# A change to a kernel

A Trainium2 kernel in Tile for eight cores. Each change is traced through the code before it is run; then its result is given, and at the end why.

## The inputs

From the reference program:

~~~python
D_MODEL = 1024
BATCH = 1
SEQ = 2048
DEPTH = 1
MIX_WIDTH = 2 * D_MODEL
CHUNK = 128
GMLP_WIDTH = MIX_WIDTH // 2
GMLP_HEADS = 8
GMLP_HEAD_DIM = GMLP_WIDTH // GMLP_HEADS
SSD_WIDTH = MIX_WIDTH - GMLP_WIDTH
SSD_HEAD_DIM = 64
SSD_HEADS = SSD_WIDTH // SSD_HEAD_DIM
SSD_GROUPS = 4
HEADS_PER_GROUP = SSD_HEADS // SSD_GROUPS
D_STATE = 128
CONV_WIDTH = 4
CONV_DIM = SSD_WIDTH + 2 * SSD_GROUPS * D_STATE
IN_COLS = 3 * GMLP_WIDTH + SSD_WIDTH + CONV_DIM + SSD_HEADS
SPLITS = (GMLP_WIDTH, 2 * GMLP_WIDTH, 3 * GMLP_WIDTH,
          3 * GMLP_WIDTH + SSD_WIDTH, 3 * GMLP_WIDTH + SSD_WIDTH + CONV_DIM)
EPS = 1e-6
DT_MIN = 1e-3
DT_MAX = 1e-1
kernel_name = "hymba_gmlp_ssd_hybrid"
_first_inputs = setup_float32
_narrow_inputs = setup_float32
~~~

The reference program's inputs, by name, type and shape, before any split over the cores:

~~~text
x: bfloat16 [1, 2048, 1024]
pre_norm_w: bfloat16 [1, 1024]
w_in: bfloat16 [1, 1024, 6160]
gmlp_v_norm_w: bfloat16 [1, 1024]
gmlp_v_norm_b: bfloat16 [1, 1024]
gmlp_ws: bfloat16 [1, 8, 128, 128]
gmlp_bs: bfloat16 [1, 8, 128]
gmlp_norm_w: bfloat16 [1, 1024]
conv_w: bfloat16 [1, 4, 2048]
conv_b: bfloat16 [1, 2048]
dt_bias: bfloat16 [1, 16]
a_log: bfloat16 [1, 16]
d_skip: bfloat16 [1, 16]
ssd_norm_w: bfloat16 [1, 1024]
w_out: bfloat16 [1, 2048, 1024]
post_norm_w: bfloat16 [1, 1024]
~~~

## The kernel

This version passes the check below.

~~~python
import numpy as np
from concourse import mybir
import concourse.bass as bass
from concourse.libnrt import PhysicalAddress, logical_to_physical_core_id
from concourse.kernels.custom_comms.operand import get_peer_info
A = mybir.AluOpType
AF = mybir.ActivationFunctionType
BF = mybir.dt.bfloat16
F32 = mybir.dt.float32
X = mybir.AxisListType.X
P = 128
D = 1024
NCORE = 8
TOK = 256
HALO = 3
GROUP = [list(range(8))]
C_U, C_V, C_ZG, C_Z, C_X, C_DT = 0, 1024, 2048, 3072, 4096, 6144
EPS = 1e-6
def input_shard_spec():
    return {}
def core_address(arm, logical):
    return PhysicalAddress.from_phys(logical_to_physical_core_id(logical, arm.node_id_4), node_id=arm.node_id_4)
def peer(arm, src, dst):
    return get_peer_info(core_address(arm, src), core_address(arm, dst))
def kernel(tc, ins, outs):
    nc = tc.nc
    v, s, g, pe, sp = nc.vector, nc.scalar, nc.gpsimd, nc.tensor, nc.sync
    out = outs[0]
    x = ins["x"][0]
    w_in = ins["w_in"][0].rearrange("(k p) c -> p k c", p=P)
    w_out = ins["w_out"][0].rearrange("(k p) c -> p k c", p=P)
    from contextlib import ExitStack
    with ExitStack() as es:
        cst = es.enter_context(tc.sbuf_pool(name="cst", bufs=1))
        wp = es.enter_context(tc.sbuf_pool(name="wp", bufs=1))
        wk = es.enter_context(tc.sbuf_pool(name="wk", bufs=2))
        pA = es.enter_context(tc.psum_pool(name="pA", bufs=8))
        def bank(dtype=F32):
            return pA.tile([P, 512 if dtype == F32 else 1024], dtype, name="bank", tag="bank")
        def t2k(name):
            return wk.tile([P, 1024], BF, name=name, tag="t2k", bufs=6)
        ET = mybir.EngineType
        es1 = ExitStack()
        def wtile(name, slot=None):
            return wp.tile([P, 8, 1024], BF, name=name, tag=slot or name)
        def wpart(t, c0, lo, hi, ks=(0, 8), e=sp):
            e.dma_start(out=t[:, ks[0]:ks[1], lo:hi], in_=w_in[:, ks[0]:ks[1], c0 + lo:c0 + hi])
        w_bc, w_xs = wtile("w_bc"), wtile("w_xs")
        wpart(w_bc, C_X + 1024, 0, 512, (0, 1), s)
        s.preload_act_table_set("natural_log_exp_and_others")
        pid = sp.partition_id()
        apid = s.partition_id()
        xt = cst.tile([P, 2, D], BF, name="xt")
        NH = HALO * 8
        xh = cst.tile([NH, P], BF, name="xh")
        hm = cst.tile([NH, NH + 1], F32, name="hm")
        mask_np = np.ones((8, NH, NH + 1), np.float32)
        mask_np[:, :, :NH] = np.kron(np.eye(HALO), np.ones((8, 8)))
        mask_np[0, :, NH] = 0.0
        htab = nc.inline_tensor(mask_np)
        for lo in (0, 512):
            sp.dma_start(out=xt[:, 0, lo:lo + 512], in_=x[bass.ds(pid * TOK, P), lo:lo + 512])
        sp.dma_start(out=xt[:, 1, :], in_=x[bass.ds(pid * TOK + P, P), :])
        s.dma_start(out=xh[:], in_=x[bass.ds((apid * TOK + 2048 - HALO) % 2048, HALO), :].rearrange("t (k p) -> (t k) p", p=P))
        s.dma_start(out=hm[:], in_=htab[bass.ds(apid, 1), :, :].rearrange("a p o -> (a p) o"))
        rows = cst.tile([P, P], BF, name="rows")
        g.dma_start(out=rows[80:88, :], in_=ins["pre_norm_w"][0].rearrange("(j p) -> j p", p=P))
        g.dma_start(out=rows[0:64, :], in_=ins["conv_w"][0].rearrange("k (j p) -> (k j) p", p=P))
        g.dma_start(out=rows[88:96, :], in_=ins["gmlp_bs"][0])
        g.dma_start(out=rows[64:80, :], in_=ins["conv_b"][0].rearrange("(j p) -> j p", p=P))
        def wload(name, c0, slot=None):
            t = wtile(name, slot)
            for lo in (0, 512):
                wpart(t, c0, lo, lo + 512)
            return t
        def brow(nm):
            t = cst.tile([P, 1024], BF, name="b_" + nm)
            return t, sp.dma_start(out=t[:], in_=ins[nm].broadcast_to([P, 1024]))
        wdt = cst.tile([P, 8, 16], BF, name="wdt")
        sm = cst.tile([P, 3, 16], BF, name="sm")
        for ks in ((1, 3), (3, 5), (5, 8)):
            wpart(w_bc, C_X + 1024, 0, 512, ks)
        sp.dma_start(out=wdt[:], in_=w_in[:, :, C_DT:C_DT + 16])
        for i, nm in enumerate(("dt_bias", "a_log", "d_skip")):
            sp.dma_start(out=sm[:, i, :], in_=ins[nm].broadcast_to([P, 16]))
        for ks in ((0, 2), (2, 5), (5, 8)):
            wpart(w_xs, C_X, 0, 512, ks)
        wpart(w_xs, C_X, 512, 1024)
        wpart(w_bc, C_X + 1024, 512, 1024)
        w_v = wload("w_v", C_V)
        wsr = cst.tile([P, 8, P], BF, name="wsr")
        sp.dma_start(out=wsr[:], in_=ins["gmlp_ws"][0].rearrange("h t s -> t h s"))
        vw, _ = brow("gmlp_v_norm_w")
        vb, _ = brow("gmlp_v_norm_b")
        w_z = wload("w_z", C_Z, "w_bc")
        w_zg = wload("w_zg", C_ZG)
        w_u = wload("w_u", C_U)
        def late_loads(trigger):
            wo = [None, None]
            rows_ = []
            loads = []
            for nm in ("ssd_norm_w", "gmlp_norm_w", "post_norm_w"):
                t, d = brow(nm)
                rows_.append(t)
                loads.append(d)
            for hf in (1, 0):
                wo[hf] = wtile(f"wo{hf}", ("w_v", "w_xs")[hf])
                for i in range(2):
                    loads.append(sp.dma_start(out=wo[hf][:, 4 * i:4 * i + 4, :], in_=w_out[:, 8 * hf + 4 * i:8 * hf + 4 * i + 4, :]))
            tc.add_manual_dep(loads[0].ins, trigger.ins.name, mybir.DependencyInfo(mybir.DependencyClass.Sync, mybir.DependencyReason.DATA))
            return rows_, wo
        onesb = cst.tile([P, P], BF, name="onesb")
        ident = cst.tile([P, P], BF, name="ident")
        ones = cst.tile([P, P], F32, name="ones")
        U = cst.tile([P, P], F32, name="U")
        Ub = cst.tile([P, P], BF, name="Ub")
        Ls = cst.tile([P, P], F32, name="Ls")
        Lsb = cst.tile([P, P], BF, name="Lsb")
        nhalf = cst.tile([P, 1], F32, name="nhalf")
        epsc = cst.tile([P, 1], F32, name="epsc")
        Ux = wp.tile([P, P, 16], BF, name="Ux", tag="Ux")
        cT = cst.tile([P, 96], F32, name="cT")
        cTb = cst.tile([P, 88], BF, name="cTb")
        hT = cst.tile([P, 8, HALO + TOK], BF, name="hT")
        ssq = cst.tile([P, 4], F32, name="ssq")
        rst = cst.tile([P, 4], F32, name="rst")
        diag = cst.tile([P, 2, P], BF, name="diag")
        diagh = cst.tile([HALO * 8, HALO * 8], BF, name="diagh")
        sm32 = cst.tile([P, 3, 16], F32, name="sm32")
        aneg = cst.tile([P, 16], F32, name="aneg")
        dtr = cst.tile([P, 2, 16], F32, name="dtr")
        dta = cst.tile([P, 2, 16], F32, name="dta")
        dt = cst.tile([P, 2, 16], F32, name="dt")
        da = cst.tile([P, 2, 16], F32, name="da")
        dab = cst.tile([P, 2, 16], BF, name="dab")
        xbc = cst.tile([P, 16, TOK], BF, name="xbc")
        ex = cst.tile([P, 3, 2, 16], F32, name="ex")
        fdt = cst.tile([P, 2, 16], BF, name="fdt")
        fde = cst.tile([P, 2, 16], F32, name="fde")
        fdeb = cst.tile([P, 2, 16], BF, name="fdeb")
        fdc = cst.tile([P, 16], BF, name="fdc")
        dcore = cst.tile([P, 16], F32, name="dcore")
        dec = cst.tile([P, 2, 16, P], BF, name="dec")
        vn = cst.tile([P, 2, 1024], BF, name="vn")
        Bt = cst.tile([P, 2, 512], BF, name="Bt")
        xdt = cst.tile([P, 2, 1024], BF, name="xdt")
        xde = cst.tile([P, 2, 1024], BF, name="xde")
        xdc = wp.tile([P, 1024], BF, name="xdc", tag="xdc")
        send = cst.tile([P, 8, 132], BF, name="send")
        got = cst.tile([P, 8, 132], BF, name="got")
        back = cst.tile([P, 8, P], BF, name="back")
        sinit = cst.tile([P, 8, P], BF, name="sinit")
        sinit1 = cst.tile([P, 8, P], BF, name="sinit1")
        sz = cst.tile([P, 2, 1024], BF, name="sz")
        sg = cst.tile([P, 2, 1024], BF, name="sg")
        ypre = cst.tile([P, 2, 1024], BF, name="ypre")
        wsT = cst.tile([P, 8, P], BF, name="wsT")
        yT = wp.tile([P, 2, 16, P], BF, name="yT", tag="yT")
        M = dec
        ug = sg
        sinf = [sinit[:].rearrange("p r f -> p (r f)"), sinit1[:].rearrange("p r f -> p (r f)")]
        def hc(k, c):
            return hT[:, k, HALO + c * P:HALO + (c + 1) * P]
        def tok(j, c):
            return xbc[:, j, c * P:(c + 1) * P]
        def per_head(ap, n=16):
            return ap.rearrange("p (h d) -> p h d", h=n)
        def hb(fac, n=16):
            return fac.unsqueeze(2).broadcast_to([P, n, 64])
        def half(n):
            return slice(n * 512, (n + 1) * 512)
        def rstd(dst, src, n):
            s.activation(dst, src, AF.Ln, bias=epsc[:dst.shape[0], :], scale=1.0 / n)
            s.activation(dst, dst, AF.Exp, scale=-0.5)
        es.enter_context(tc.manual_schedule(engines={ET.PE, ET.Activation, ET.DVE, ET.Pool, ET.SP}))
        wsrc = t2k("wsrc")
        v.memset(wsrc[:, 0:512], 0.0)
        v.memset(epsc[:], EPS)
        v.memset(ssq[:], 0.0)
        v.memset(ones[:], 1.0)
        v.memset(nhalf[:], -0.5)
        g.memset(onesb[:], 1.0)
        def select(dst, src, pattern, op, cm):
            g.affine_select(out=dst, in_=src, pattern=pattern, compare_op=op, fill=0.0, base=0, channel_multiplier=cm)
        select(ident[:], onesb[:], [[1, P]], A.is_equal, -1)
        select(Lsb[:], onesb[:], [[-1, P]], A.is_gt, 1)
        select(Ub[:], onesb[:], [[1, P]], A.is_ge, -1)
        select(U[:], ones[:], [[1, P]], A.is_ge, -1)
        select(Ls[:], ones[:], [[-1, P]], A.is_gt, 1)
        cc = es1.enter_context(tc.collective(replica_groups=GROUP, shared_outs=[got[:], sinit[:]], sems=2))
        wps = bank()
        def warm(n, cols=512):
            for _ in range(n):
                pe.matmul(wps[:, 0:cols], lhsT=wsrc[:, 0:128], rhs=wsrc[:, 0:cols], start=True, stop=True)
        def xmm(ps, wt, m, lo, hi):
            for k in range(8):
                pe.matmul(ps[:, lo:hi], lhsT=wt[:, k, m * P:(m + 1) * P], rhs=hT[:, k, lo:hi], start=k == 0, stop=k == 7)
        def xmm4(pss, wt, lo, hi, ks):
            for k in ks:
                for m, ps in enumerate(pss):
                    pe.matmul(ps[:, lo:hi], lhsT=wt[:, k, m * P:(m + 1) * P], rhs=hT[:, k, lo:hi], start=k == 0, stop=k == 7)
        def h_diag(c):
            v.tensor_scalar(out=diag[:, c], in0=ident[:], scalar1=rst[:, c:c + 1], scalar2=None, op0=A.mult)
        def h_t(c):
            res = [bank(), bank()]
            for k in range(8):
                pe.matmul(res[k // 4][:, (k % 4) * P:(k % 4 + 1) * P], lhsT=xt[:, c, k * P:(k + 1) * P], rhs=diag[:, c], start=True, stop=True)
            return res
        def h_evac(c, pss, groups):
            for lo, hi in groups:
                v.tensor_tensor(out=hT[:, lo:hi, HALO + c * P:HALO + (c + 1) * P],
                                in0=pss[lo // 4][:, lo % 4 * P:(lo % 4 + hi - lo) * P].rearrange("p (k t) -> p k t", t=P),
                                in1=cTb[:, 80 + lo:80 + hi].unsqueeze(2).broadcast_to([P, hi - lo, P]), op=A.mult)
        junk0, junk1 = t2k("junk"), t2k("junk")
        warm(9)
        cps = bank(BF)
        pe.transpose(cps[:, 0:96], rows[:96, :], ident[:96, :96])
        s.activation(junk0[:, 0:512], xt[:, 0, 0:512], AF.Square, scale=1.0 / 32, accum_out=ssq[:, 0:1])
        v.scalar_tensor_tensor(out=junk0[:, 512:1024], in0=xt[:, 0, 512:1024], scalar=1.0 / D, in1=xt[:, 0, 512:1024], op0=A.mult, op1=A.mult, accum_out=ssq[:, 3:4])
        g.tensor_scalar(out=rst[:, 3:4], in0=ssq[:, 0:1], scalar1=EPS, scalar2=None, op0=A.add)
        s.activation(junk1[:NH, 0:P], xh[:], AF.Square, accum_out=ssq[:NH, 2:3])
        hps = bank()
        pe.matmul(hps[:NH, 0:1], lhsT=hm[:, 0:NH], rhs=ssq[:NH, 2:3], start=True, stop=True)
        s.activation(rst[:, 0:1], ssq[:, 3:4], AF.Ln, bias=rst[:, 3:4])
        s.activation(rst[:, 0:1], rst[:, 0:1], AF.Exp, scale=-0.5)
        rstd(rst[:NH, 2:3], hps[:NH, 0:1], D)
        s.activation(junk1[:], xt[:, 1, :], AF.Square, scale=1.0 / 32, accum_out=ssq[:, 1:2])
        v.tensor_copy(cT[:], cps[:, 0:96])
        v.tensor_copy(cTb[:], cps[:, 0:88])
        h_diag(0)
        p0 = h_t(0)
        v.tensor_scalar(out=diagh[:], in0=ident[:NH, :NH], scalar1=rst[:NH, 2:3], scalar2=hm[:, NH:NH + 1], op0=A.mult, op1=A.mult)
        ph = bank()
        pe.matmul(ph[:, 0:NH], lhsT=xh[:], rhs=diagh[:], start=True, stop=True)
        h_evac(0, p0, ((0, 2),))
        v.tensor_tensor(out=hT[:, :, 0:HALO], in0=ph[:, 0:NH].rearrange("p (t k) -> p k t", k=8),
                        in1=cTb[:, 80:88].unsqueeze(2).broadcast_to([P, 8, HALO]), op=A.mult)
        h_evac(0, p0, ((2, 4), (4, 6), (6, 8)))
        rstd(rst[:, 1:2], ssq[:, 1:2], 1)
        select(Ux[:], onesb[:, 0:16].unsqueeze(1).broadcast_to([P, P, 16]), [[1, P], [0, 16]], A.is_ge, -1)
        h_diag(1)
        psB = [bank() for _ in range(4)]
        xmm4(psB, w_bc, 0, HALO + P, range(4))
        p1 = h_t(1)
        h_evac(1, p1, ((0, 4),))
        for k in range(4, 8):
            s.activation(hc(k, 1), p1[1][:, (k - 4) * P:(k - 3) * P], AF.Copy, scale=cT[:, 80 + k:81 + k])
        xmm4(psB, w_bc, 0, HALO + P, range(4, 8))
        dps = bank()
        for c in range(2):
            for k in range(8):
                pe.matmul(dps[:, c * 16:(c + 1) * 16], lhsT=hc(k, c), rhs=wdt[:, k, :], start=k == 0, stop=k == 7)
        v.tensor_copy(sm32[:], sm[:])
        s.activation(aneg[:], sm32[:, 1, :], AF.Exp)
        v.tensor_tensor(out=dtr[:], in0=dps[:, 0:32].rearrange("p (c h) -> p c h", c=2),
                        in1=sm32[:, 0, :].unsqueeze(1).broadcast_to([P, 2, 16]), op=A.add)
        v.scalar_tensor_tensor(out=dta[:], in0=dtr[:], scalar=-1.0, in1=dtr[:], op0=A.mult, op1=A.max)
        s.activation(dta[:], dta[:], AF.Exp, scale=-1.0)
        s.activation(dta[:], dta[:], AF.Ln, bias=1.0)
        v.scalar_tensor_tensor(out=dt[:], in0=dtr[:], scalar=0.0, in1=dta[:], op0=A.max, op1=A.add)
        v.scalar_tensor_tensor(out=da[:], in0=dt[:], scalar=-1.0, in1=aneg[:].unsqueeze(1).broadcast_to([P, 2, 16]), op0=A.mult, op1=A.mult)
        v.tensor_copy(dab[:], da[:])
        g.tensor_copy(fdt[:], dt[:])
        sr = []
        for c in range(2):
            r_ = wk.tile([P, P, 16], BF, name="sr")
            v.tensor_tensor(out=r_[:], in0=Ux[:], in1=dab[:, c].unsqueeze(1).broadcast_to([P, P, 16]), op=A.mult)
            sr.append(r_)
        def xraw4(wt):
            raw = wk.tile([P, HALO + TOK, 4], BF, name="raw", bufs=3)
            pss = [bank() for _ in range(4)]
            xmm4(pss, wt, 0, HALO + TOK, range(8))
            for i, ps in enumerate(pss):
                s.activation(raw[:, :, i], ps[:, 0:HALO + TOK], AF.Copy)
            return raw
        def xraw(wt, m0, first=None):
            raw = wk.tile([P, HALO + TOK, 4], BF, name="raw", bufs=3)
            for i in range(4):
                ps = first[i] if first else bank()
                xmm(ps, wt, m0 + i, HALO + P if first else 0, HALO + TOK)
                s.activation(raw[:, :, i], ps[:, 0:HALO + TOK], AF.Copy)
            return raw
        def conv(raw, j0):
            parts = []
            for k in range(4):
                tap = cTb[:, k * 16 + j0:k * 16 + j0 + 4].unsqueeze(1).broadcast_to([P, TOK, 4])
                tmp = t2k("tmp")
                v.tensor_tensor(out=tmp[:].rearrange("p (t i) -> p t i", i=4), in0=raw[:, k:k + TOK, :], in1=tap, op=A.mult)
                parts.append(tmp)
                if k == 2:
                    v.tensor_tensor(out=parts[0][:], in0=parts[0][:], in1=parts[1][:], op=A.add)
            v.tensor_tensor(out=parts[2][:], in0=parts[2][:], in1=parts[3][:], op=A.add)
            v.tensor_tensor(out=parts[0][:], in0=parts[0][:], in1=parts[2][:], op=A.add)
            return parts[0][:].rearrange("p (t i) -> p t i", i=4)
        def silus(acc, j0):
            for i in range(4):
                s.activation(xbc[:, j0 + i, :], acc[:, :, i], AF.Silu, bias=cT[:, 64 + j0 + i:65 + j0 + i])
        def segs(c):
            for q in range(4):
                ps = bank()
                pe.matmul(ps[:], lhsT=Lsb[:], rhs=sr[c][:, 32 * q:32 * q + 32, :].rearrange("p l h -> p (l h)"), start=True, stop=True)
                s.activation(dec[:, c, :, 32 * q:32 * q + 32], ps[:].rearrange("p (l h) -> p h l", h=16), AF.Exp)
        def proj(wt, c, only=None):
            res = []
            for n in range(2) if only is None else (only,):
                ps = bank()
                for k in range(8):
                    pe.matmul(ps[:], lhsT=hc(k, c), rhs=wt[:, k, half(n)], start=k == 0, stop=k == 7)
                res.append(ps)
            return res
        def v_stats(ps):
            st = wk.tile([P, 2, 6], F32, name="st")
            for n in range(2):
                v.bn_stats(st[:, n, :], ps[n][:])
            mv = wk.tile([P, 2], F32, name="mv")
            v.bn_aggr(mv[:], st[:].rearrange("p a b -> p (a b)"))
            r = wk.tile([P, 1], F32, name="r")
            v.tensor_scalar(out=r[:], in0=mv[:, 1:2], scalar1=EPS, scalar2=None, op0=A.add)
            g.tensor_tensor(out=r[:], in0=r[:], in1=nhalf[:, 0:1], op=A.pow)
            return mv, r
        def v_norm(c, ps, mv, r):
            nm = wk.tile([P, 1], F32, name="nm")
            v.scalar_tensor_tensor(out=nm[:], in0=mv[:, 0:1], scalar=-1.0, in1=r[:], op0=A.mult, op1=A.mult)
            for n in range(2):
                s.activation(vn[:, c, half(n)], ps[n][:], AF.Identity, bias=nm[:], scale=r[:])
        def v_scale(c):
            g.tensor_tensor(out=vn[:, c, :], in0=vn[:, c, :], in1=vw[:], op=A.mult)
        def v_bias(c):
            v.tensor_tensor(out=vn[:, c, :], in0=vn[:, c, :], in1=vb[:], op=A.add)
        def gate(dst, wt, c):
            for n, ps in enumerate(proj(wt, c)):
                s.activation(dst[:, c, half(n)], ps[:], AF.Silu)
        def b_tok(c):
            ps = bank(BF)
            for q in range(4):
                pe.transpose(ps[:, q * P:(q + 1) * P], tok(8 + q, c), ident[:])
            s.activation(Bt[:, c, :], ps[:, 0:512], AF.Copy)
        def cb_mm(c):
            ps = bank()
            for q in range(4):
                pe.matmul(ps[:, q * P:(q + 1) * P], lhsT=tok(8 + q, c), rhs=tok(12 + q, c), start=True, stop=True)
            return ps
        def cb_m(c, ps):
            cb = wk.tile([P, 4, P], BF, name="cb")
            v.tensor_tensor(out=cb[:], in0=ps[:].rearrange("p (q l) -> p q l", q=4), in1=Ub[:].unsqueeze(1).broadcast_to([P, 4, P]), op=A.mult)
            for q in range(4):
                v.tensor_tensor(out=M[:, c, 4 * q:4 * q + 4, :], in0=dec[:, c, 4 * q:4 * q + 4, :],
                                in1=cb[:, q].unsqueeze(1).broadcast_to([P, 4, P]), op=A.mult)
        def x_tr(c):
            ps = bank(BF)
            for j in range(8):
                pe.transpose(ps[:, j * P:(j + 1) * P], tok(j, c), ident[:])
            return ps
        def x_copy(ps):
            xk = t2k("xk")
            s.activation(xk[:], ps[:], AF.Copy)
            return xk
        def x_fac(e, dst, src, fac):
            e.tensor_tensor(out=per_head(dst), in0=per_head(src), in1=hb(fac), op=A.mult)
        def state():
            for n in range(2):
                ps = bank()
                for q in (2 * n, 2 * n + 1):
                    cols = slice(q * 256, (q + 1) * 256)
                    lc = slice((q % 2) * 256, (q % 2 + 1) * 256)
                    pe.matmul(ps[:, lc], lhsT=Bt[:, 0, q * P:(q + 1) * P], rhs=xdc[:, cols], start=True, stop=False)
                    pe.matmul(ps[:, lc], lhsT=Bt[:, 1, q * P:(q + 1) * P], rhs=xde[:, 1, cols], start=False, stop=True)
                s.activation(send[:, 4 * n:4 * n + 4, 0:128], ps[:].rearrange("p (r f) -> p r f", r=4), AF.Copy)
        def ydiag(c):
            for n in range(2):
                ps = bank()
                for h in range(8 * n, 8 * n + 8):
                    hl = h - 8 * n
                    pe.matmul(ps[:, hl * 64:(hl + 1) * 64], lhsT=M[:, c, h, :], rhs=xdt[:, c, h * 64:(h + 1) * 64], start=True, stop=True)
                s.activation(ypre[:, c, half(n)], ps[:], AF.Copy)
        def local_state():
            S0 = wp.tile([P, 1024], BF, name="S0", tag="xdc")
            for n in range(2):
                ps = bank()
                for q in (2 * n, 2 * n + 1):
                    lc = slice((q % 2) * 256, (q % 2 + 1) * 256)
                    pe.matmul(ps[:, lc], lhsT=Bt[:, 0, q * P:(q + 1) * P], rhs=xde[:, 0, q * 256:(q + 1) * 256], start=True, stop=True)
                s.activation(S0[:, half(n)], ps[:], AF.Copy)
            return S0
        def ws_tr():
            ps = bank(BF)
            for h in range(8):
                pe.transpose(ps[:, h * P:(h + 1) * P], wsr[:, h, :], ident[:])
            return ps
        def scan():
            pre = wk.tile([P, 8, P], F32, name="pre", tag="sr")
            dj = got[:, :, 128:132].bitcast(F32)
            v.memset(pre[:, 0, :], 0.0)
            for j in range(7):
                for e in range(2):
                    hh = slice(e * 64, (e + 1) * 64)
                    v.scalar_tensor_tensor(out=pre[:, j + 1, hh], in0=pre[:, j, hh], scalar=dj[:, j, e:e + 1], in1=got[:, j, hh], op0=A.mult, op1=A.add)
            v.tensor_copy(back[:], pre[:])
        def to_yT(ysrc, c, j0, parts=1):
            ps = bank(BF)
            for j in range(8):
                pe.transpose(ps[:, j * P:(j + 1) * P], ysrc[:, j * P:(j + 1) * P], ident[:])
            w = 8 // parts
            for i in range(0, 8, w):
                s.activation(yT[:, c, j0 + i:j0 + i + w, :].rearrange("p j t -> p (j t)"), ps[:, i * P:(i + w) * P], AF.Copy)
        def norm_stat(y, ng):
            w = 1024 // ng
            junk = t2k("junk")
            ss = wk.tile([P, 8], F32, name="ss", bufs=4)
            for h in range(ng):
                hh = slice(h * w, (h + 1) * w)
                s.activation(junk[:, hh], y[:, hh], AF.Square, accum_out=ss[:, h:h + 1])
            rstd(ss[:, 0:ng], ss[:, 0:ng], w)
            return ss
        def norm_w(y, wrow, e=g):
            yw = t2k("yw")
            e.tensor_tensor(out=yw[:], in0=y[:], in1=wrow[:], op=A.mult)
            return yw
        def norm_apply(yw, ss, ng):
            w = 1024 // ng
            for h in range(ng):
                hh = slice(h * w, (h + 1) * w)
                v.tensor_scalar(out=yw[:, hh], in0=yw[:, hh], scalar1=ss[:, h:h + 1], scalar2=None, op0=A.mult)
        def yoff(c):
            res = []
            for n in range(2):
                ps = bank()
                for q in (2 * n, 2 * n + 1):
                    lc = slice((q % 2) * 256, (q % 2 + 1) * 256)
                    pe.matmul(ps[:, lc], lhsT=tok(12 + q, c), rhs=sinf[c][:, q * 256:(q + 1) * 256], start=True, stop=True)
                res.append(ps)
            return res
        def ssd(c, pss):
            y = t2k("y")
            for n, ps in enumerate(pss):
                v.tensor_tensor(out=per_head(y[:, half(n)], 8), in0=per_head(ps[:], 8), in1=hb(ex[:, 1, c, 8 * n:8 * n + 8], 8), op=A.mult)
            v.tensor_tensor(out=y[:], in0=y[:], in1=ypre[:, c, :], op=A.add)
            v.tensor_tensor(out=y[:], in0=y[:], in1=sz[:, c, :], op=A.mult)
            return y
        def u_gate(c, pss):
            for n, ps in enumerate(pss):
                v.tensor_tensor(out=ug[:, c, half(n)], in0=ps[:], in1=sg[:, c, half(n)], op=A.mult)
        def spat(c):
            res = []
            for n in range(2):
                ps = bank()
                for h in range(4 * n, 4 * n + 4):
                    hl = h - 4 * n
                    pe.matmul(ps[:, hl * P:(hl + 1) * P], lhsT=wsT[:, h, :], rhs=vn[:, c, h * P:(h + 1) * P], start=True, stop=True)
                res.append(ps)
            return res
        def gmlp(c, pss):
            y = t2k("y")
            for n, ps in enumerate(pss):
                for h in range(4 * n, 4 * n + 4):
                    hh = slice(h * P, (h + 1) * P)
                    hl = h - 4 * n
                    v.scalar_tensor_tensor(out=y[:, hh], in0=ps[:, hl * P:(hl + 1) * P], scalar=cT[:, 88 + h:89 + h], in1=ug[:, c, hh], op0=A.add, op1=A.mult)
            return y
        def spans(acc):
            return [slice(0, 512), slice(512, 1024)] if len(acc) == 2 else [slice(0, 512), slice(512, 896), slice(896, 1024)]
        def outproj(c, hf, acc, only=None, ks=range(8)):
            for n in range(len(acc)) if only is None else only:
                sl = spans(acc)[n]
                for k in ks:
                    pe.matmul(acc[n][:, 0:sl.stop - sl.start], lhsT=yT[:, c, 8 * hf + k, :], rhs=wo[hf][:, k, sl], start=hf == 1 and k == 0, stop=hf == 0 and k == 7)
        def finish(c, acc, pieces):
            t = t2k("t")
            junk = t2k("junk")
            so = wk.tile([P, 3], F32, name="so")
            o = t2k("o")
            last = len(acc) - 1
            for n, (a_, sl) in enumerate(zip(acc, spans(acc))):
                a_ = a_[:, 0:sl.stop - sl.start]
                s.activation(junk[:, sl], a_, AF.Square, scale=1.0 / 32, accum_out=so[:, n:n + 1])
                if n == 0:
                    g.tensor_scalar(out=so[:, 0:1], in0=so[:, 0:1], scalar1=EPS, scalar2=None, op0=A.add)
                elif n < last:
                    g.tensor_tensor(out=so[:, 0:1], in0=so[:, n:n + 1], in1=so[:, 0:1], op=A.add)
                v.tensor_tensor(out=t[:, sl], in0=a_, in1=pw[:, sl], op=A.mult)
            rs = so[:, last:last + 1]
            s.activation(rs, rs, AF.Ln, bias=so[:, 0:1])
            s.activation(rs, rs, AF.Exp, scale=-0.5)
            orow = out[0].rearrange("(r c p) f -> c p r f", c=2, p=P)[c]
            w = 1024 // pieces
            cols = [slice(n * w, (n + 1) * w) for n in range(pieces)]
            for sl in cols:
                v.scalar_tensor_tensor(out=o[:, sl], in0=t[:, sl], scalar=rs, in1=xt[:, c, sl], op0=A.mult, op1=A.add)
            for sl in (half(0), half(1)):
                (sp, s)[c].dma_start(out=orow[:, 0, sl], in_=o[:, sl])
            base = (0, 4)[c]
            for arm in tc.SwitchCoreId([ET.Pool, ET.SP]):
                r = arm.logical % 8
                if r == 0:
                    if c == 0:
                        fc.wait_entry_barrier(synchronizes=[e[:] for e in evt])
                    near, far = (sum(peer(arm, arm.logical + k, arm.logical).peer_dma_mask.bit_count() for k in ks) for ks in (range(1, 4), range(4, 8)))
                    for n, sl in enumerate(cols):
                        for q, (lo, hi) in enumerate(((0, 3), (3, 7))):
                            dst = every(c, sl)[:, lo:hi]
                            fc.wait_inc(fc.sems[base + 2 * n + q], (near, far)[q], acquire=[dst])
                            sp.dma_start(out=orow[:, 1 + lo:1 + hi, sl], in_=dst)
                else:
                    to = peer(arm, arm.logical, arm.logical - r)
                    for n, sl in enumerate(cols):
                        fc.remote_dma(every(c, sl)[:, r - 1], o[:, sl], remote_sem=fc.sems[base + 2 * n + int(r > 3)],
                                      pid=to.peer_pid, routing_id=to.peer_routing_id, dma_engine_mask=to.peer_dma_mask)
        rawB = xraw(w_bc, 0, psB)
        rawX0 = xraw4(w_xs)
        lps = bank()
        daf = da[:].rearrange("p c h -> p (c h)")
        pe.matmul(lps[:, 0:32], lhsT=Ls[:], rhs=daf, start=True, stop=True)
        pe.matmul(lps[:, 32:64], lhsT=U[:], rhs=daf, start=True, stop=True)
        pe.matmul(lps[:, 64:96], lhsT=ones[:], rhs=daf, start=True, stop=True)
        s.activation(ex[:].rearrange("p a c h -> p (a c h)"), lps[:, 0:96], AF.Exp)
        segs(0)
        aB = conv(rawB, 8)
        segs(1)
        v.tensor_tensor(out=fde[:], in0=dt[:], in1=ex[:, 0], op=A.mult)
        v.tensor_copy(fdeb[:], fde[:])
        v.tensor_tensor(out=fdc[:], in0=fde[:, 0], in1=ex[:, 2, 1], op=A.mult)
        g.tensor_tensor(out=dcore[:], in0=ex[:, 2, 0], in1=ex[:, 2, 1], op=A.mult)
        g.tensor_copy(send[:, :, 128:132].bitcast(F32), dcore[:].rearrange("p (r e) -> p r e", e=2))
        aX0 = conv(rawX0, 0)
        rawX1 = xraw(w_xs, 4)
        silus(aB, 8)
        rawC = xraw(w_bc, 4)
        silus(aX0, 0)
        aX1 = conv(rawX1, 4)
        silus(aX1, 4)
        b_tok(0)
        b_tok(1)
        pv0 = proj(w_v, 0)
        px1 = x_tr(1)
        px0 = x_tr(0)
        mv0 = v_stats(pv0)
        x_fac(v, xde[:, 1, :], px1[:], fdeb[:, 1])
        x_fac(v, xdc[:], px0[:], fdc[:])
        v_norm(0, pv0, *mv0)
        v_scale(0)
        xk0 = x_copy(px0)
        xk1 = x_copy(px1)
        aC = conv(rawC, 12)
        silus(aC, 12)
        pv1 = proj(w_v, 1)
        state()
        x_fac(g, xdt[:, 0, :], xk0[:], fdt[:, 0])
        mv1 = v_stats(pv1)
        v_norm(1, pv1, *mv1)
        inc = cc.remote_dma_broadcast_einops(got[:], send[:], remote_sem=cc.sems[0], rearrange="R p S f -> S p R f")
        cc.wait_inc(cc.sems[0], inc, acquire=[got[:]])
        gate(sz, w_z, 0)
        pc0 = cb_mm(0)
        pc1 = cb_mm(1)
        cb_m(0, pc0)
        scan()
        x_fac(g, xdt[:, 1, :], xk1[:], fdt[:, 1])
        x_fac(g, xde[:, 0, :], xk0[:], fdeb[:, 0])
        inc = cc.remote_dma_broadcast_einops(sinit[:], back[:], remote_sem=cc.sems[1], rearrange="R p S f -> S p R f")
        (sw, gw, pw), wo = late_loads(cc.last_trigger)
        cc.wait_inc(cc.sems[1], inc, acquire=[sinit[:]])
        es1.close()
        cb_m(1, pc1)
        pw_ = ws_tr()
        v.tensor_tensor(out=wsT[:], in0=pw_[:].rearrange("p (h t) -> p h t", h=8), in1=Ub[:].unsqueeze(1).broadcast_to([P, 8, P]), op=A.mult)
        gate(sz, w_z, 1)
        v_scale(1)
        v_bias(0)
        ydiag(0)
        xD = wp.tile([P, 2, 1024], BF, name="xD", tag="Ux")
        x_fac(g, xD[:, 0, :], xk0[:], sm[:, 2, :])
        x_fac(g, xD[:, 1, :], xk1[:], sm[:, 2, :])
        gate(sg, w_zg, 0)
        S0 = local_state()
        ydiag(1)
        for c in range(2):
            g.tensor_tensor(out=ypre[:, c, :], in0=ypre[:, c, :], in1=xD[:, c, :], op=A.add)
        gate(sg, w_zg, 1)
        v_bias(1)
        v.tensor_tensor(out=per_head(sinf[1]), in0=per_head(sinf[0]), in1=hb(ex[:, 2, 0]), op=A.mult)
        v.tensor_tensor(out=sinf[1], in0=sinf[1], in1=S0[:], op=A.add)
        s.preload_act_table_set("natural_log_exp_and_others")
        po0 = yoff(0)
        po1 = yoff(1)
        pu0 = proj(w_u, 0)
        y0 = ssd(0, po0)
        s0 = norm_stat(y0, 4)
        w0 = norm_w(y0, sw)
        y1 = ssd(1, po1)
        norm_apply(w0, s0, 4)
        u_gate(0, pu0)
        w1 = norm_w(y1, sw)
        s1 = norm_stat(y1, 4)
        psp0 = spat(0)
        g0 = gmlp(0, psp0)
        pu1 = proj(w_u, 1, 0)
        norm_apply(w1, s1, 4)
        to_yT(w0, 0, 8)
        pu1 += proj(w_u, 1, 1)
        evt = [wp.tile([P, 7 * 1024], BF, name=f"every{c}", tag=("w_zg", "w_u")[c]) for c in range(2)]
        def every(c, sl):
            w = sl.stop - sl.start
            return evt[c][:, 7 * sl.start:7 * sl.stop].rearrange("p (r f) -> p r f", f=w)
        fc = es.enter_context(tc.collective(replica_groups=GROUP, shared_outs=[e[:] for e in evt], sems=12))
        sg0 = norm_stat(g0, 8)
        wg0 = norm_w(g0, gw)
        u_gate(1, pu1)
        norm_apply(wg0, sg0, 8)
        acc0 = [bank(), bank()]
        outproj(0, 1, acc0, (0,))
        to_yT(w1, 1, 8)
        outproj(0, 1, acc0, (1,), range(6))
        to_yT(wg0, 0, 0, 2)
        outproj(0, 1, acc0, (1,), range(6, 8))
        psp1 = spat(1)
        g1 = gmlp(1, psp1)
        sg1 = norm_stat(g1, 8)
        wg1 = norm_w(g1, gw)
        norm_apply(wg1, sg1, 8)
        outproj(0, 0, acc0)
        acc1 = [bank() for _ in range(3)]
        outproj(1, 1, acc1, (0,))
        finish(0, acc0, 2)
        to_yT(wg1, 1, 0)
        outproj(1, 1, acc1, (1, 2))
        outproj(1, 0, acc1)
        finish(1, acc1, 4)
~~~

## The check

Each version is built for the chip and then run in the instruction-level simulator with its race detector on. The run must end, and the outputs must be finite and agree with the reference within bounds. A version can fail by a data race, a semaphore race, a deadlock, NaN or inf, wrong values, a read of memory that it has not written, or a refusal by the build. The simulator fills memory that was never written with NaN and refuses most reads of bytes that still belong to an earlier tile. Tile gives a tile its slot at its first write; tiles of one tag take their slots in the order in which the code first writes them, while other ready work may be reordered; a deadlock over slots is found when the kernel is built.

## Change 1, to the kernel above

~~~diff
--- before.py
+++ after.py
@@ -111,10 +111,7 @@
             return rows_, wo
         onesb = cst.tile([P, P], BF, name="onesb")
         ident = cst.tile([P, P], BF, name="ident")
-        ones = cst.tile([P, P], F32, name="ones")
-        U = cst.tile([P, P], F32, name="U")
         Ub = cst.tile([P, P], BF, name="Ub")
-        Ls = cst.tile([P, P], F32, name="Ls")
         Lsb = cst.tile([P, P], BF, name="Lsb")
         nhalf = cst.tile([P, 1], F32, name="nhalf")
         epsc = cst.tile([P, 1], F32, name="epsc")
@@ -133,6 +130,7 @@
         dt = cst.tile([P, 2, 16], F32, name="dt")
         da = cst.tile([P, 2, 16], F32, name="da")
         dab = cst.tile([P, 2, 16], BF, name="dab")
+        dal = cst.tile([P, 2, 16], BF, name="dal")
         xbc = cst.tile([P, 16, TOK], BF, name="xbc")
         ex = cst.tile([P, 3, 2, 16], F32, name="ex")
         fdt = cst.tile([P, 2, 16], BF, name="fdt")
@@ -177,7 +175,6 @@
         v.memset(wsrc[:, 0:512], 0.0)
         v.memset(epsc[:], EPS)
         v.memset(ssq[:], 0.0)
-        v.memset(ones[:], 1.0)
         v.memset(nhalf[:], -0.5)
         g.memset(onesb[:], 1.0)
         def select(dst, src, pattern, op, cm):
@@ -185,8 +182,6 @@
         select(ident[:], onesb[:], [[1, P]], A.is_equal, -1)
         select(Lsb[:], onesb[:], [[-1, P]], A.is_gt, 1)
         select(Ub[:], onesb[:], [[1, P]], A.is_ge, -1)
-        select(U[:], ones[:], [[1, P]], A.is_ge, -1)
-        select(Ls[:], ones[:], [[-1, P]], A.is_gt, 1)
         cc = es1.enter_context(tc.collective(replica_groups=GROUP, shared_outs=[got[:], sinit[:]], sems=2))
         wps = bank()
         def warm(n, cols=512):
@@ -235,17 +230,18 @@
         h_evac(0, p0, ((0, 2),))
         v.tensor_tensor(out=hT[:, :, 0:HALO], in0=ph[:, 0:NH].rearrange("p (t k) -> p k t", k=8),
                         in1=cTb[:, 80:88].unsqueeze(2).broadcast_to([P, 8, HALO]), op=A.mult)
-        h_evac(0, p0, ((2, 4), (4, 6), (6, 8)))
+        h_evac(0, p0, ((2, 4), (4, 6)))
         rstd(rst[:, 1:2], ssq[:, 1:2], 1)
         select(Ux[:], onesb[:, 0:16].unsqueeze(1).broadcast_to([P, P, 16]), [[1, P], [0, 16]], A.is_ge, -1)
         h_diag(1)
+        h_evac(0, p0, ((6, 8),))
         psB = [bank() for _ in range(4)]
-        xmm4(psB, w_bc, 0, HALO + P, range(4))
+        xmm4(psB, w_bc, 0, HALO + P, range(5))
         p1 = h_t(1)
         h_evac(1, p1, ((0, 4),))
         for k in range(4, 8):
             s.activation(hc(k, 1), p1[1][:, (k - 4) * P:(k - 3) * P], AF.Copy, scale=cT[:, 80 + k:81 + k])
-        xmm4(psB, w_bc, 0, HALO + P, range(4, 8))
+        xmm4(psB, w_bc, 0, HALO + P, range(5, 8))
         dps = bank()
         for c in range(2):
             for k in range(8):
@@ -260,6 +256,7 @@
         v.scalar_tensor_tensor(out=dt[:], in0=dtr[:], scalar=0.0, in1=dta[:], op0=A.max, op1=A.add)
         v.scalar_tensor_tensor(out=da[:], in0=dt[:], scalar=-1.0, in1=aneg[:].unsqueeze(1).broadcast_to([P, 2, 16]), op0=A.mult, op1=A.mult)
         v.tensor_copy(dab[:], da[:])
+        v.tensor_tensor(out=dal[:], in0=da[:], in1=dab[:], op=A.subtract)
         g.tensor_copy(fdt[:], dt[:])
         sr = []
         for c in range(2):
@@ -389,7 +386,8 @@
             return ps
         def scan():
             pre = wk.tile([P, 8, P], F32, name="pre", tag="sr")
-            dj = got[:, :, 128:132].bitcast(F32)
+            dj = wk.tile([P, 8, 2], F32, name="dj")
+            v.tensor_tensor(out=dj[:], in0=got[:, :, 128:130], in1=got[:, :, 130:132], op=A.add)
             v.memset(pre[:, 0, :], 0.0)
             for j in range(7):
                 for e in range(2):
@@ -458,13 +456,13 @@
                     v.scalar_tensor_tensor(out=y[:, hh], in0=ps[:, hl * P:(hl + 1) * P], scalar=cT[:, 88 + h:89 + h], in1=ug[:, c, hh], op0=A.add, op1=A.mult)
             return y
         def spans(acc):
-            return [slice(0, 512), slice(512, 1024)] if len(acc) == 2 else [slice(0, 512), slice(512, 896), slice(896, 1024)]
+            return [slice(0, 512), slice(512, 896), slice(896, 1024)]
         def outproj(c, hf, acc, only=None, ks=range(8)):
             for n in range(len(acc)) if only is None else only:
                 sl = spans(acc)[n]
                 for k in ks:
                     pe.matmul(acc[n][:, 0:sl.stop - sl.start], lhsT=yT[:, c, 8 * hf + k, :], rhs=wo[hf][:, k, sl], start=hf == 1 and k == 0, stop=hf == 0 and k == 7)
-        def finish(c, acc, pieces):
+        def finish_a(c, acc, between=None):
             t = t2k("t")
             junk = t2k("junk")
             so = wk.tile([P, 3], F32, name="so")
@@ -478,9 +476,13 @@
                 elif n < last:
                     g.tensor_tensor(out=so[:, 0:1], in0=so[:, n:n + 1], in1=so[:, 0:1], op=A.add)
                 v.tensor_tensor(out=t[:, sl], in0=a_, in1=pw[:, sl], op=A.mult)
+                if n == 0 and between:
+                    between()
             rs = so[:, last:last + 1]
             s.activation(rs, rs, AF.Ln, bias=so[:, 0:1])
             s.activation(rs, rs, AF.Exp, scale=-0.5)
+            return t, o, rs
+        def finish_b(c, t, o, rs, pieces):
             orow = out[0].rearrange("(r c p) f -> c p r f", c=2, p=P)[c]
             w = 1024 // pieces
             cols = [slice(n * w, (n + 1) * w) for n in range(pieces)]
@@ -508,10 +510,9 @@
         rawB = xraw(w_bc, 0, psB)
         rawX0 = xraw4(w_xs)
         lps = bank()
-        daf = da[:].rearrange("p c h -> p (c h)")
-        pe.matmul(lps[:, 0:32], lhsT=Ls[:], rhs=daf, start=True, stop=True)
-        pe.matmul(lps[:, 32:64], lhsT=U[:], rhs=daf, start=True, stop=True)
-        pe.matmul(lps[:, 64:96], lhsT=ones[:], rhs=daf, start=True, stop=True)
+        for i, lt in enumerate((Lsb, Ub, onesb)):
+            for part in (dab, dal):
+                pe.matmul(lps[:, 32 * i:32 * i + 32], lhsT=lt[:], rhs=part[:].rearrange("p c h -> p (c h)"), start=part is dab, stop=part is dal)
         s.activation(ex[:].rearrange("p a c h -> p (a c h)"), lps[:, 0:96], AF.Exp)
         segs(0)
         aB = conv(rawB, 8)
@@ -520,7 +521,9 @@
         v.tensor_copy(fdeb[:], fde[:])
         v.tensor_tensor(out=fdc[:], in0=fde[:, 0], in1=ex[:, 2, 1], op=A.mult)
         g.tensor_tensor(out=dcore[:], in0=ex[:, 2, 0], in1=ex[:, 2, 1], op=A.mult)
-        g.tensor_copy(send[:, :, 128:132].bitcast(F32), dcore[:].rearrange("p (r e) -> p r e", e=2))
+        dc2 = dcore[:].rearrange("p (r e) -> p r e", e=2)
+        g.tensor_copy(send[:, :, 128:130], dc2)
+        g.tensor_tensor(out=send[:, :, 130:132], in0=dc2, in1=send[:, :, 128:130], op=A.subtract)
         aX0 = conv(rawX0, 0)
         rawX1 = xraw(w_xs, 4)
         silus(aB, 8)
@@ -606,22 +609,22 @@
         wg0 = norm_w(g0, gw)
         u_gate(1, pu1)
         norm_apply(wg0, sg0, 8)
-        acc0 = [bank(), bank()]
+        acc0 = [bank() for _ in range(3)]
         outproj(0, 1, acc0, (0,))
         to_yT(w1, 1, 8)
-        outproj(0, 1, acc0, (1,), range(6))
+        outproj(0, 1, acc0, (1,))
         to_yT(wg0, 0, 0, 2)
-        outproj(0, 1, acc0, (1,), range(6, 8))
+        outproj(0, 1, acc0, (2,))
         psp1 = spat(1)
         g1 = gmlp(1, psp1)
         sg1 = norm_stat(g1, 8)
-        wg1 = norm_w(g1, gw)
-        norm_apply(wg1, sg1, 8)
+        wg1 = norm_w(g1, gw, v)
         outproj(0, 0, acc0)
         acc1 = [bank() for _ in range(3)]
         outproj(1, 1, acc1, (0,))
-        finish(0, acc0, 2)
+        fin0 = finish_a(0, acc0, lambda: norm_apply(wg1, sg1, 8))
         to_yT(wg1, 1, 0)
+        finish_b(0, *fin0, 2)
         outproj(1, 1, acc1, (1, 2))
         outproj(1, 0, acc1)
-        finish(1, acc1, 4)
+        finish_b(1, *finish_a(1, acc1), 4)
~~~

### Trace

1. Hunks in order.
- Constants: `ones`, `U`, `Ls` (F32 [128,128]) leave `cst`; `dal` (BF [128,2,16]) enters.
- The `ones` memset on DVE and two selects on Pool go.
- `h_evac(0, p0, ((6, 8),))` moves behind `h_diag(1)`; the k split of `psB` becomes 5+3.
- `dal` is computed on DVE.
- `scan`: `dj` becomes a `wk` tile, hi plus lo from `got`.
- `spans` always gives three pieces; `finish` splits into `finish_a` and `finish_b`.
- `lps`: six bf16 matmuls in place of three fp32 ones.
- `send` columns 128..131 now hold bf16 hi and lo.
- Tail: `acc0` takes three banks, `norm_w(g1)` moves to DVE, `norm_apply(wg1)` runs inside `finish_a(0)`.

2. Removed names. `U[:]`, `Ls[:]` and `ones[:]` were read only by the two deleted selects and the three `lps` matmuls. `Ux` and `onesb` are other tiles. No dangling reference remains. Space shrinks by 1536 bytes per partition against 64 for `dal` and 128 for two `dj` slots.

3. Evacuation order. Does any matmul now read `hT` early? The first `xmm4` runs k=0..4 over columns 0..130. k=4 comes from group (4,6), written before it, and the halo columns 0..2 are written for all eight k. k=5..7 run after `h_t(1)`; k=6,7 depend on group (6,8), which is earlier in DVE order than anything that waits on PE's second part. DVE order is evac (2,4), (4,6), `h_diag(1)`, evac (6,8). `h_diag(1)` needs `rst[:,1]`, made by ACT from `xt` alone. No cycle starts here.

4. Banks of that region. First writes: wps 0, cps 1, hps 2, p0 3 and 4, ph 5, psB 6, 7 and two freed slots, then p1 twice and dps on freed slots. Slot 3, if reused, needs p0[0] released, by evac (2,4). Slot 4 needs p0[1] released, by evac (6,8), which waits only on ACT's `rstd`. Both come without PE reaching `dps`. Start flags: k=0 alone has start, k=7 alone stop, and each of the four groups has its own bank, so the 5+3 split adds the same eight terms.

5. `lps`. `Lsb`, `Ub` and `onesb` use the same patterns as `Ls`, `U` and `ones`, so 0 and 1 are exact in bf16. `dal = da - dab` takes F32 and BF inputs, DVE computes in fp32, and the output is bf16. Hi plus lo carries about 16 to 17 bits of `da`, so the exponent inputs move by roughly 1e-5 relative. Do the start flags wipe earlier sums? The Trainium skill's PSUM page states that a first matmul clears bits, not data, over the whole bank and the quadrants written. Trip i=0 writes columns 0..31 with `dab` (start), then `dal` adds because those bits are set. Trip i=1 clears all bits, overwrites 32..63, then adds `dal`. Trip i=2 does 64..95. No group is open when the next starts, and columns 0..31 keep their data. `part is dab` compares the same Python objects, so the flags are right.

6. `send` and `got`. `dc2` is [128,8,2]; `send[:, :, 128:130]` has that shape, and so has `130:132`. All 132 columns are written: 0..127 by `state`, 128..131 by the two Pool operations. The second Pool operation reads what the first wrote. The GPSIMD page of the skill warns that consecutive Pool instructions are no barrier between cores, but that concerns partitions of another core; these operations stay on their own partitions, and Tile tracks the read after write besides. All operands are SBUF. The broadcast still carries 132 bf16 columns.

7. `dj`. The added instruction reads `got` after `cc.wait_inc(cc.sems[0], inc, acquire=[got[:]])`, and its writer is DVE, as are its readers. `dj[:, j, e:e+1]` is an F32 [128,1] scalar for j=0..6, e=0,1; index (j,e) holds hi(e)+lo(e), the same place the bitcast gave. Relative error is near 2^-17.

8. `outproj` on three banks. Spans are 512, 384 and 128 columns, each within a bank. For c=0: piece 0 over hf=1, then piece 1, then piece 2, each with k=0..7, start at k=0; then `outproj(0, 0, acc0)` adds all three and stops at k=7. `yT[:, 0, 8:16]` comes from `to_yT(w0, 0, 8)` and `yT[:, 0, 0:8]` from `to_yT(wg0, 0, 0, 2)`, both before their readers.

9. Does the extra bank make a slot cycle? First writes run acc0[0], w1 transposes, acc0[1], wg0 transposes, acc0[2], psp1 twice, acc1[0], wg1 transposes, acc1[1], acc1[2]. `pu1`'s second bank is freed by `u_gate(1, pu1)`, earlier on DVE than `gmlp(1, psp1)`. acc0[0] is freed by ACT's Square and DVE's product for n=0. Both wait only on `outproj(0, 0, acc0)`, earlier on PE. The wg1 transposes need `norm_apply(wg1)`, which DVE runs straight after that n=0 product, with `sg1` from ACT earlier. acc0[1] is freed by the n=1 pair. Every wait points back in program order.

10. `t2k`, six slots. Counting from wg1=k: junk k+1, t k+2, o k+3, then k+4, k+5, k+6. Before them come g0, its junk, wg0, g1, its junk and wg1. g0 was last read by `norm_w(g0, gw)`, wg0 by its transposes on PE, g1 by ACT's squares and DVE's `norm_w`. The junk of `norm_stat(y1, 4)` is finished on ACT. Last, o of c=1 needs wg1's transposes done, and those precede `outproj(1, 0, acc1)`. Moving `o`'s first write to `finish_b(0)` leaves it ahead of `finish_a(1)`'s tiles.

11. `finish_a` for c=0 has last=2. so[0] gets EPS at n=0, so[1] is added at n=1, and Ln reads so[2] with bias so[0]: the full sum over 1024 columns. `return t, o, rs` matches `finish_b(c, t, o, rs, pieces)`. ACT runs three Squares, Ln, Exp, then the wg1 copy; the Pool additions wait on ACT's Squares. Could the Pool branch of `finish_b(0)` stall PE? Pool's sends there wait on `o`, whose DVE producers depend on nothing after it; the entry barrier, which also waits on the other cores, keeps its text.

12. Semaphores. Pieces 2 and 4 use base 0 with 0..3 and base 4 with 4..11, within `sems=12`. The barrier, waits and remote sends keep their text, and SP and Pool meet c=0 before c=1.

13. Weighing. No ordering, slot or shape fault was found. The riskiest new access is the reuse of a freed bank by the wg1 transposes, which Tile orders behind the bank's earlier users. Next is the hi/lo exchange, closed by `in0=got[:, :, 128:130], in1=got[:, :, 130:132]`. The forecast is that the version passes.

Verdict before the run: it passes the check (chance of passing: 90 in 100).

### Result

The version passed the check.

## Why change 1 passed

A near version produced NaN or inf:

~~~text
concourse.bass_interp.WorkerFailure: Worker process crashed during simulation: 5 (exit code 1)
Worker 5 raised bass_rust.NonfiniteError: send_195 has 128 nan elements, 0.7575757575757576%
~~~

From that version to this one:

~~~diff
--- before.py
+++ after.py
@@ -387,5 +387,6 @@
         def scan():
             pre = wk.tile([P, 8, P], F32, name="pre", tag="sr")
-            dj = got[:, :, 128:132].bitcast(F32)
+            dj = wk.tile([P, 8, 2], F32, name="dj")
+            v.tensor_tensor(out=dj[:], in0=got[:, :, 128:130], in1=got[:, :, 130:132], op=A.add)
             v.memset(pre[:, 0, :], 0.0)
             for j in range(7):
@@ -521,5 +522,7 @@
         v.tensor_tensor(out=fdc[:], in0=fde[:, 0], in1=ex[:, 2, 1], op=A.mult)
         g.tensor_tensor(out=dcore[:], in0=ex[:, 2, 0], in1=ex[:, 2, 1], op=A.mult)
-        g.tensor_copy(send[:, :, 128:132].bitcast(F32), dcore[:].rearrange("p (r e) -> p r e", e=2))
+        dc2 = dcore[:].rearrange("p (r e) -> p r e", e=2)
+        g.tensor_copy(send[:, :, 128:130], dc2)
+        g.tensor_tensor(out=send[:, :, 130:132], in0=dc2, in1=send[:, :, 128:130], op=A.subtract)
         aX0 = conv(rawX0, 0)
         rawX1 = xraw(w_xs, 4)
~~~

The place most likely to break is the decay factor packed beside the bf16 state in `send`. The near version wrote it with `send[:, :, 128:132].bitcast(F32)`, so each fp32 number sits in two bf16 columns. The low half is an arbitrary bit pattern, and read as bf16 it can be a NaN although the fp32 number is finite.

The message fits. 128 elements at 0.7575757575757576% give 16896 = 128 × 132, one slice of `send`, and 128 is one column of 132 over 128 partitions. The all-ones matrix gives every partition the same column sum, so one bad low half shows on all of them. Which head it was is not named; the low half is the likely column.

The new lines store real bf16 numbers: `g.tensor_copy(send[:, :, 128:130], dc2)`, then the residual in `130:132`. `scan` adds both into the F32 tile `dj`. Finite decays now give finite elements.

The rule, that `send` is tested for finiteness as bf16, comes from the message. The original passing kernel has the same bitcast; only its values protected it. A DMA without cast copies bytes, so the near version would likely be harmless on a chip; not run.

The trace in hindsight. The forecast was right. Steps 6 and 7 reach the deciding lines, but treat them as shapes and precision: "the same place the bitcast gave" never asks whether the old low half is finite as bf16, and step 13 ranks bank reuse first.

Step 3 is false in "from `xt` alone": `rstd` also reads `epsc[:]`, a DVE memset issued earlier. Step 9 is false in "Both wait only on `outproj(0, 0, acc0)`": the DVE product also reads `pw`, loaded by SP. Step 4 is false in "which waits only on ACT's `rstd`": evac (6,8) also reads `p0[1]`, written on PE by `h_t(0)`, and `cTb`, a DVE copy issued earlier. None of these undoes its step's conclusion.

Recounted, the order of first writes in the bank and `t2k` tags and the semaphores 0..3 and 4..11 hold. The pass settles the doubts on bank reuse and hi/lo precision in this run.

To carry over. When a change alters values carried as fp32 bits inside a bf16 buffer that is sent, check whether either 16-bit half, read as bf16, can be NaN or inf; an earlier pass may rest on the data.
